# A change to a kernel

A Trainium2 kernel in Tile for eight cores. Each change is traced through the code before it is run; then its result is given, and at the end why.

## The inputs

From the reference program:

~~~python
D_MODEL = 1024
BATCH = 1
SEQ = 512
DEPTH = 1
CHUNK = 64
EPS = 1e-6
HG_HEADS = 8
HG_DK = 128
HG_DV = D_MODEL // HG_HEADS
HG_WIDTH_K = HG_HEADS * HG_DK
HG_WIDTH_V = HG_HEADS * HG_DV
GDN_QK_HEADS = 8
GDN_V_HEADS = 16
GDN_DK = 128
GDN_DV = 128
GDN_WIDTH_K = GDN_QK_HEADS * GDN_DK
GDN_WIDTH_V = GDN_V_HEADS * GDN_DV
CONV_K = 4
D_FF = 2816
IN_SIZES = (HG_WIDTH_K, HG_WIDTH_K, HG_WIDTH_V, HG_WIDTH_V,
            GDN_WIDTH_K, GDN_WIDTH_K, GDN_WIDTH_V, GDN_V_HEADS, GDN_V_HEADS, GDN_WIDTH_V,
            D_MODEL, D_MODEL)
IN_WIDTH = sum(IN_SIZES)
kernel_name = "hgrn2_gdn_gated_macaron_block"
_drawn_inputs = setup_float32
def setup_float32(seed: int = 0) -> dict:
    key = jax.random.key(0)
    ks = jax.random.split(key, 20)
    f32 = jnp.float32
    L = DEPTH
    def dense(k, shape):
        return jax.random.normal(k, shape, f32) * shape[-2] ** -0.5
    def gain(k, shape):
        return 1.0 + 0.05 * jax.random.normal(k, shape, f32)
    A = jax.random.uniform(ks[8], (L, GDN_V_HEADS), f32, 1.0, 16.0)
    dt = jnp.exp(jax.random.uniform(ks[9], (L, GDN_V_HEADS), f32, math.log(1e-3), math.log(1e-1)))
    dt_bias = dt + jnp.log(-jnp.expm1(-dt))
    return {
        "x": jax.random.normal(ks[0], (BATCH, SEQ, D_MODEL), f32),
        "ffn1_norm": gain(ks[1], (L, D_MODEL)),
        "ffn1_w_in": dense(ks[2], (L, D_MODEL, 2 * D_FF)),
        "ffn1_w_out": dense(ks[3], (L, D_FF, D_MODEL)),
        "mix_norm": gain(ks[4], (L, D_MODEL)),
        "w_in": dense(ks[5], (L, D_MODEL, IN_WIDTH)),
        "hgrn_lb_logits": 0.5 * jax.random.normal(ks[6], (L + 1, HG_WIDTH_K), f32),
        "hgrn_out_norm": gain(ks[7], (L, HG_DV)),
        "gdn_conv_w": 0.5 * jax.random.normal(ks[10], (L, CONV_K, 2 * GDN_WIDTH_K + GDN_WIDTH_V), f32),
        "gdn_a_log": jnp.log(A),
        "gdn_dt_bias": dt_bias,
        "gdn_out_norm": gain(ks[11], (L, GDN_DV)),
        "w_branch_hgrn": dense(ks[12], (L, HG_WIDTH_V, D_MODEL)),
        "w_branch_gdn": dense(ks[13], (L, GDN_WIDTH_V, D_MODEL)),
        "w_out": dense(ks[14], (L, D_MODEL, D_MODEL)),
        "ffn2_norm": gain(ks[15], (L, D_MODEL)),
        "ffn2_w_in": dense(ks[16], (L, D_MODEL, 2 * D_FF)),
        "ffn2_w_out": dense(ks[17], (L, D_FF, D_MODEL)),
        "final_norm": gain(ks[18], (D_MODEL,)),
    }
def setup_float32(seed=0):
    import zlib
    import numpy as np
    out = dict(_drawn_inputs(seed))
    spreads = {}
    factors = {'hgrn_lb_logits': 3.155, 'hgrn_out_norm': 3.602, 'gdn_out_norm': 3.592, 'ffn2_norm': 3.122}
    for name, (base, spread) in spreads.items():
        noise = np.random.default_rng([zlib.crc32(name.encode()), seed]).standard_normal(out[name].shape)
        drawn = base * np.exp(spread * noise) if base else spread * noise
        out[name] = __import__('jax').numpy.asarray(drawn.astype(out[name].dtype))
    for name, factor in factors.items():
        out[name] = (out[name] * factor).astype(out[name].dtype)
    return out
def setup_inputs():
    return {k: jnp.asarray(v).astype(jnp.bfloat16) for k, v in setup_float32(0).items()}
~~~

## The kernel

This version passes the check below. Parts that the changes do not touch are left out, as marked.

~~~python
import numpy as np
import ml_dtypes
from concourse import mybir, bass
F32 = mybir.dt.float32
BF = mybir.dt.bfloat16
AF = mybir.ActivationFunctionType
OP = mybir.AluOpType
AX = ("core_a", "core_b", "hbm")
G8 = [list(range(8))]
HALF = 256
NL = 7
OFF = dict(hq=0, hf=1024, hi=2048, hg=3072, gq=4096, gk=5120, gv=6144, ga=8192, gb=8208, gz=8224,
           gh=10272, gg=11296)
# ... lines 14 to 25 left out
def _consts():
    i = np.arange(128)
    P, T = np.meshgrid(i, i, indexing="ij")
# ... lines 29 to 62 left out
class Sched:
    def __init__(self, slots):
        self.free = {}
        self.slots = {k: [0.0] * n for k, n in slots.items()}
        self.live = []
        self.dma = 0.0
        self.n = 0
    def spawn(self, gen, prio=0, t=0.0):
        self.n += 1
        st = dict(g=gen, prio=prio, t=t, join=0.0, eng=None, n=self.n)
        self.live.append(st)
        self.step(st)
    def step(self, st):
        prev, self.cur = getattr(self, "cur", None), st
# ... lines 77 to 80 left out
        self.cur = prev
    def now(self):
        return self.cur["t"]
    def exchange(self, ev, dur):
        t = max(self.now() + 0.6, self.dma)
        self.dma = t + dur
        ev.t = self.dma + 1.3
    def est(self, st):
# ... lines 89 to 93 left out
        eng, dur, acq, rel, par = r
# ... lines 95 to 103 left out
    def run(self):
        while self.live:
# ... lines 106 to 119 left out
            t, st = min(((t, st) for t, st in c if t <= t0 + 0.08), key=lambda q: (q[1]["prio"], q[0], q[1]["n"]))
            eng, dur, acq, rel, par = st["req"]
# ... lines 122 to 133 left out
def S(eng, dur, acq=(), rel=(), par=False):
    return (eng, dur, (acq,) if isinstance(acq, str) else acq, (rel,) if isinstance(rel, str) else rel, par)
def pe(n, cols):
    return n * max(cols, 64) * 0.00046
def dv(n, x=1):
    return 0.08 + n / 960 / x
def ac(n):
    return 0.1 + n / 1200
def kernel(tc, ins, outs):
    nc = tc.nc
    carr, coff = _consts()
    cdram = nc.inline_tensor(carr, name="kconsts")
    pid = nc.sync.partition_id()
    NSEM = 2 * (3 + 1 + 3 + 1 + 1 + 3 + 1)
    with tc.sbuf_pool(name="per", bufs=1) as per, \
            tc.sbuf_pool(name="wk", bufs=2) as wk, \
            tc.psum_pool(name="ps", bufs=1) as ps:
        def P(shape, dt, name):
            return per.tile(shape, dt, name=name)
        def W(shape, dt, name, bufs=2):
            return wk.tile(shape, dt, name=name, tag=name, bufs=bufs)
        def MM(name="mm"):
            return ps.tile([128, 512], F32, name=name, tag="mm", bufs=2)
        def MX(shape, name="mx", dt=F32, tag="mx", bufs=4):
            return ps.tile(shape, dt, name=name, tag=tag, bufs=bufs)
        act = nc.scalar.activation
        V = nc.vector
        PE = nc.tensor
        PL = nc.gpsimd
        HB = HALF + 4
        rh1 = [[P([128, 8, HALF], BF, f"rha{h}{m}") for m in range(3)] for h in range(2)]
        rh2 = ro = rh1
        rx1 = [P([128, 8, HB], BF, f"rx1{h}") for h in range(2)]
        rx2 = rx1
# ... lines 168 to 170 left out
        rf = [t[:].rearrange("p r (b f) -> p r b f", b=2) for t in ryf]
        allr = [t[:] for hh in (rh1,) for l in hh for t in l] + [t[:] for l in (rx1, ryf) for t in l]
        with tc.collective(replica_groups=G8, shared_outs=allr, sems=NSEM) as cc:
            semi = [0]
            def bcast(dst, src, pat):
                s = cc.sems[semi[0]]
                semi[0] += 1
                inc = cc.remote_dma_broadcast_einops(dst, src, remote_sem=s, repeat=pat)
                cc.wait_inc(s, inc, acquire=[dst])
            dma = nc.sync.dma_start
            chain = []
            def cdma(depth=3, **kw):
                i = nc.sync.dma_start(**kw)
                if len(chain) >= depth:
                    tc.add_manual_dep(i.ins, chain[-depth].ins.name,
# ... lines 186 to 191 stand in the diff
            dma(out=xt[:, 0, :], in_=xv[:, 0, :])
            dma(out=xt[:, 1, :], in_=xv[:, 1, :])
            C = P([128, carr.shape[1]], BF, "C")
            dma(out=C[:, 0:256], in_=cdram[:, 0:256])
            def cst(k):
                o, n = coff[k]
# ... lines 198 to 204 stand in the diff
            def load_win(dst, src, ld):
                sv = src[0, :, :].rearrange("(k p) c -> p k c", p=128)
                for k0 in (0, 4):
                    ld(out=dst[:, k0:k0 + 4, 0:352], in_=sv[:, k0:k0 + 4, bass.ds(pid * 352, 352)])
                    ld(out=dst[:, k0:k0 + 4, 352:704], in_=sv[:, k0:k0 + 4, bass.ds(pid * 352 + 2816, 352)])
            load_win(W1, ins["ffn1_w_in"], dma)
# ... lines 211 to 214 left out
            def load_wout(name):
                t = wo
                sv = ins[name][0, :, :].rearrange("(r q) c -> q r c", r=8)
                for m in range(2):
                    cdma(out=t[:, 4 * m:4 * m + 4, 0:2, :],
                         in_=sv[0:256, 4 * m:4 * m + 4, :].rearrange("(p m) r c -> p r m c", m=2))
# ... lines 221 to 262 stand in the diff
                PL.tensor_scalar(out=dst, in0=src, scalar1=mult, scalar2=add, op0=OP.mult, op1=OP.add)
                PL.tensor_tensor(out=dst, in0=dst, in1=mhalf[:, 0:n], op=OP.pow)
            gcol1 = P([128, 8], F32, "gcol1")
            vc = P([128, 31], F32, "vc")
            gnc = P([128, 3], F32, "gnc")
            diag = P([128, 4, 4, 128], BF, "diag")
            bcs = P([128, 260], F32, "bcs")
            lbB = P([128, 128], F32, "lbB")
            nea = P([128, 2], F32, "nea")
            dtb = bcs[:, 258:260]
# ... lines 273 to 275 left out
            u1 = [P([128, 8, HALF], BF, f"u1{h}") for h in range(2)]
            hid = [[P([128, HALF], BF, f"hid{h}{m}") for m in range(3)] for h in range(2)]
            xoT = P([128, 512], BF, "xoT")
            h1 = P([128, 512], F32, "h1")
            u2 = u3 = u1
            xc = P([128, 4, 3 + 512], BF, "xc")
# ... lines 282 to 285 left out
            hfm = P([128, 4, 128], F32, "hfm")
            gab = P([128, 4, 4], F32, "gab")
            Sh = P([128, 128], BF, "Sh")
            Sg = P([128, 2, 128], BF, "Sg")
            kh = P([128, 4, 128], BF, "kh")
            khT = P([128, 4, 128], BF, "khT")
            gg_ = P([128, 4, 2], BF, "gg_")
            beta = P([128, 4, 2], F32, "beta")
            hbeta = P([128, 4, 2], F32, "hbeta")
# ... lines 295 to 297 left out
            kqT = P([128, 4, 256], BF, "kqT")
# ... lines 299 to 303 left out
            wTt = P([128, 4, 2, 128], BF, "wTt")
# ... lines 305 to 322 left out
            gm3 = cst("gmask").rearrange("p (l t) -> p l t", l=7)
            sched = Sched(dict(mm=2, mx=4, po=2, st=2, ft=2, pre=2, hg=2, fin=2, sc=3))
            E = {}
            def ev(*k):
# ... lines 327 to 332 stand in the diff
                yield S("PE", 0.1, "mx")
                pt = MX([128, 32], "ptn", BF)
                PE.transpose(pt[:, 0:8], rows[0:8, :], ident[0:8, 0:8])
                yield S("DVE", 0.1, (), "mx")
                V.tensor_copy(out=gcol1[:], in_=pt[:, 0:8])
# ... lines 338 to 354 stand in the diff
                act(nea[:], bcs[:, 256:258], AF.Exp)
                yield S("DVE", 1.4)
                V.tensor_scalar(out=lbB[:], in0=lbB[:], scalar1=1.0, scalar2=None, op0=OP.add)
                V.reciprocal(lbB[:], lbB[:])
                V.tensor_scalar(out=nea[:], in0=nea[:], scalar1=-1.0, scalar2=None, op0=OP.mult)
                for tl in range(4):
                    yield S("DVE", 0.5)
                    for j in range(4):
                        c = 13 + tl * 4 + j
                        V.tensor_scalar(out=diag[:, tl, j, :], in0=ident, scalar1=vc[:, c:c + 1], scalar2=None,
                                        op0=OP.mult)
                fire("small")
            def g_xown():
                yield S("PE", 0.3, "mx")
                p = MX([128, 512], "pxo", BF)
                for b in range(4):
                    PE.transpose(p[:, b * 128:(b + 1) * 128], xo[:, b, :], ident)
                yield S("DVE", 0.35, (), "mx")
                V.tensor_copy(out=xoT[:], in_=p[:])
            def g_xprep(h):
# ... lines 375 to 392 left out
                for k2 in range(2):
# ... lines 394 to 404 left out
                    else:
                        yield S("ACT", 1.4, (), "mx", par=True)
                        for kk in range(4, 8):
                            act(u1[h][:, kk, :], p[:, kk - 4, :], AF.Copy, scale=gcol1[:, kk:kk + 1])
                yield "J"
                fire("u1", h)
            def wcols(Wt, k, base, m):
# ... lines 412 to 448 stand in the diff
                n = 0
                for m in range(3):
                    pm = 128 if m < 2 else 96
                    yield ev(key, "hid", h, m)
                    yield S("PE", pe(8, HALF), "mm" if m == 0 else ())
# ... lines 454 to 459 left out
            def g_send(h, gc, dst, key):
# ... lines 461 to 470 left out
                for i in range(2):
                    PE.matmul(p[:, i:i + 1], lhsT=sq[:, i * 128:(i + 1) * 128], rhs=ones[:, 0:1],
                              start=True, stop=True)
                yield S("DVE", 0.1, (), "mx")
                V.tensor_scalar(out=hb[:, HALF:HB].bitcast(F32), in0=p[:], scalar1=1.0 / 1024, scalar2=1e-6 / 8,
                                op0=OP.mult, op1=OP.add)
# ... lines 477 to 483 stand in the diff
                V.tensor_reduce(out=ss[:], in_=src[:, :, HALF:HB].bitcast(F32).rearrange("p r b -> p b r"),
                                axis=mybir.AxisListType.X, op=OP.add)
                yield S("POOL", 0.7)
                PL.tensor_tensor(out=ss[:], in0=ss[:], in1=mhalf[:, 0:2], op=OP.pow)
                yield S("DVE", 0.35)
                dg = W([128, 2, 128], BF, "dg")
                V.tensor_mul(dg[:], ident.unsqueeze(1).broadcast_to([128, 2, 128]),
                             ss[:].unsqueeze(2).broadcast_to([128, 2, 128]))
                yield S("PE", 0.12, "mx")
                p = MX([128, HALF], "prs")
                PE.matmul(p[:], lhsT=ones, rhs=dg[:].rearrange("p a b -> p (a b)"), start=True, stop=True)
# ... lines 495 to 504 stand in the diff
                yield from g_ffn_out(h, wo, rh1, "f1", box)
# ... lines 506 to 521 stand in the diff
                for k in range(8):
                    PE.matmul(p[:, 0:HALF], lhsT=Wm[:, k, col:col + 128], rhs=u2[h][:, k, :], start=k == 0,
                              stop=k == 7)
# ... lines 525 to 533 left out
            def g_projt(h):
# ... lines 535 to 548 left out
                fire("pt", h)
            def g_conv_in(h):
                yield ev("u", 1, h)
                sl = slice(3 + h * HALF, 3 + (h + 1) * HALF)
# ... lines 553 to 560 stand in the diff
                yield ev("u", 1, h)
                yield S("PE", pe(8, HALF), "mm")
                p = fm_mm(h, wcol["hq"])
                yield from g_silu(qT[:, hslice(h)], p, HALF, "mm", ("qT", h))
            def g_projb(h):
                yield ev("u", 1, h)
                for i in range(2):
# ... lines 568 to 575 left out
                    sched.spawn(g_silu(G2[:, 2 * h + i, :], p[:, 0:384], 384, "mm", ("G2", 2 * h + i)), 5, sched.now())
                for j, n in enumerate(("gh", "gg")):
                    yield S("PE", pe(8, HALF), "mm")
                    p = fm_mm(h, wcol[n])
                    yield S("ACT", 0.32, (), "mm", par=True)
# ... lines 581 to 630 stand in the diff
                for j in range(2):
                    if j:
                        yield S("PE", 0.25, "mx")
                    p = MX([128, 512], "pE")
                    PE.matmul(p[:], lhsT=lf[:, b, :], rhs=mall[:, j * 512:(j + 1) * 512], start=True, stop=True)
# ... lines 636 to 650 left out
                SC = W([128, 8, 128], BF, "SC", 3)
                for j in range(2):
                    yield S("PE", 0.25, "mx")
                    p = MX([128, 4, 128], "pS")
                    for i in range(4):
                        l = j * 4 + i
                        PE.matmul(p[:, i, :], lhsT=KD[:, l, :] if l < 7 else khT[:, b, :],
                                  rhs=QD[:, l, :] if l < 7 else q, start=True, stop=True)
                    yield S("DVE", 0.6, (), "mx", par=True)
# ... lines 660 to 668 stand in the diff
                yield "J"
                hst[b] = (SC, kd2, Q7, e7)
                fire("sc", b)
            def g_gdn(b):
                yield ev("xc", b // 2)
# ... lines 674 to 682 left out
                ss = W([128, 2], F32, "css", 4)
# ... lines 684 to 691 left out
                V.tensor_scalar(out=kq[:, b, 128:256], in0=s2[:, b, 0:128], scalar1=ss[:, 0:1], scalar2=None,
                                op0=OP.mult)
                V.tensor_scalar(out=kq[:, b, 0:128], in0=s2[:, b, 128:256], scalar1=ss[:, 1:2], scalar2=None,
                                op0=OP.mult)
                yield S("PE", 0.15, "mx")
# ... lines 697 to 708 stand in the diff
                gbf = gb[:].rearrange("p a b -> p (a b)")
                yield S("PE", 0.06, "mx")
                pc = MX([128, 4], "pgc")
                PE.matmul(pc[:, 0:2], lhsT=tri, rhs=gg_[:, b, :], start=True, stop=True)
                PE.matmul(pc[:, 2:4], lhsT=msuf, rhs=gg_[:, b, :], start=True, stop=True)
# ... lines 714 to 777 left out
            def g_inv(b):
                yield ev("A", b)
                A, kbe = gst[b]
                T = W([128, 2, 128], BF, "T", 4)
                U = Ufin[:, b]
                for l in range(NL):
# ... lines 784 to 797 left out
                    pu = MX([128, 2, n], "pU")
                    for hh in range(2):
                        if l == 0:
                            PE.matmul(pu[:, hh, :], lhsT=ident, rhs=ident, start=True, stop=False)
                            PE.matmul(pu[:, hh, :], lhsT=ident, rhs=Z[:, hh, :], start=False, stop=True)
                        else:
# ... lines 804 to 815 stand in the diff
                        for hh in range(2):
                            if l == 0:
                                PE.matmul(pt[:, hh, :], lhsT=ident, rhs=ident, start=True, stop=False)
                                PE.matmul(pt[:, hh, :], lhsT=Z[:, hh, :], rhs=ident, start=False, stop=True)
                            else:
                                PE.matmul(pt[:, hh, :], lhsT=ident, rhs=hv(T[:, hh, :], m, False), start=True,
# ... lines 822 to 833 stand in the diff
                    yield S("PE", pe(2, 128), "mx")
# ... lines 835 to 842 stand in the diff
                yield ev("sc", b)
                if b:
                    yield ev("st", b - 1)
                SC, kd2, Q7, e7 = hst[b]
                yield S("PE", pe(4, 128), "mx")
                pv = MX([128, 2, 128], "pvn")
                for hh in range(2):
# ... lines 850 to 858 stand in the diff
                          skip_group_check=True)
                if b > 0:
                    PE.matmul(po[:, 0, :], lhsT=Q7[:], rhs=Sh[:], start=False, stop=True, skip_group_check=True)
                    for hh in range(2):
                        PE.matmul(po[:, 1 + hh, :], lhsT=qe[:, b, hh, :], rhs=Sg[:, hh, :], start=False, stop=True,
                                  skip_group_check=True)
                for l in range(8):
                    PE.matmul(po[:, 0, :], lhsT=SC[:, l, :], rhs=vh[:, b, :], start=False, stop=True,
                              skip_group_check=True)
                yield "J"
                if b < 3:
                    yield S("PE", pe(2, 128), "mx")
                    pS = MX([128, 2, 128], "pSg")
                    for hh in range(2):
                        PE.matmul(pS[:, hh, :], lhsT=kend[:, b, hh, :], rhs=vn[:, hh, :], start=True, stop=True)
                    yield S("DVE", 0.42, (), "mx", par=True)
                    for hh in range(2):
                        if b == 0:
                            V.tensor_copy(out=Sg[:, hh, :], in_=pS[:, hh, :])
# ... lines 878 to 884 stand in the diff
                sched.spawn(g_fin(b, po), 1, sched.now() + 0.15)
                if b < 3:
# ... lines 887 to 893 stand in the diff
                        V.scalar_tensor_tensor(out=Sh[:], in0=Sh[:], scalar=e7[:], in1=pS[:], op0=OP.mult, op1=OP.add)
                    yield "J"
                fire("st", b)
            def g_fin(b, po):
# ... lines 898 to 900 left out
                ss = W([128, 3], F32, "fss", 2)
# ... lines 902 to 927 left out
            def g_tail(h):
                sl = hslice(h)
# ... lines 930 to 964 left out
                yield S("PE", pe(8, HALF), "mm")
                p = MM("pow")
                for r in range(8):
                    PE.matmul(p[:, 0:HALF], lhsT=wout[:, r, :], rhs=ry[h][:, r, :], start=r == 0, stop=r == 7)
                yield S("DVE", dv(HALF), (), "mm")
# ... lines 970 to 977 stand in the diff
                V.scalar_tensor_tensor(out=h1[:, sl], in0=box[0][:, 0:HALF], scalar=0.25, in1=h1[:, sl], op0=OP.mult,
                                       op1=OP.add)
                yield S("ACT", 0.35, par=True)
                sq = W([128, HALF], BF, "sq")
                act(sq[:], h1[:, sl], AF.Square)
# ... lines 983 to 988 left out
                pt = MX([128, 2, 128], "pft", BF)
# ... lines 990 to 1005 left out
                yield ev("rf", h)
                yield S("DVE", 0.15)
                ss = W([128, 2], F32, "ssf")
                V.tensor_reduce(out=ss[:], in_=rf[h][:, :, :, 128:130].bitcast(F32).rearrange("p r b o -> p b (r o)"),
                                axis=mybir.AxisListType.X, op=OP.add)
# ... lines 1011 to 1023 stand in the diff
            with tc.manual_schedule(engines={EN.PE, EN.Activation, EN.DVE, EN.Pool}):
                sp = sched.spawn
                sp(g_gcol(), 0, 3.0)
# ... lines 1027 to 1033 stand in the diff
                    sp(g_f1out(h), -1 + 0.1 * h)
# ... lines 1035 to 1041 stand in the diff
                    sp(g_projb(h), 6 + h)
                for b in range(4):
                    sp(g_gdn(b), 2 + 0.1 * b)
                    sp(g_pre(b), 2 + 0.1 * b)
                    sp(g_inv(b), 1 + 0.1 * b)
# ... lines 1047 to 1051 left out
~~~

## The check

Each version is built for the chip and then run in the instruction-level simulator with its race detector on. The run must end, and the outputs must be finite and agree with the reference within bounds. A version can fail by a data race, a semaphore race, a deadlock, NaN or inf, wrong values, a read of memory that it has not written, or a refusal by the build. The simulator fills memory that was never written with NaN and refuses most reads of bytes that still belong to an earlier tile. Tile gives a tile its slot at its first write; tiles of one tag take their slots in the order in which the code first writes them, while other ready work may be reordered; a deadlock over slots is found when the kernel is built. The race detector takes semaphore waits and drains, with what follows from them, as order. Queue order serves between TensorE's matmuls and transposes, except in the row-tile case below; on another engine it does not order a compute instruction's write after an earlier compute instruction's read, whatever the distance. It also counts as data races, when nothing orders them, two engines on one PSUM bank and 32-partition quadrant, reads included; two matmuls from different row tiles of one tiling mode into one bank and quadrant; and two Pool instructions in which different Q7 cores both read or both write the same 16 partitions, the cores being counted from each operand's start partition. A wait on an engine's compute instruction covers its earlier compute instructions. Most reads of SBUF or PSUM bytes last written under another tensor's name are refused, padding included.

## Change 1, to the kernel above

~~~diff
--- before.py
+++ after.py
@@ -186,6 +186,7 @@
                                       mybir.DependencyInfo(mybir.DependencyClass.Sync, mybir.DependencyReason.DATA),
                                       reason="bound the DMA queue")
                 chain.append(i)
+                return i
             x = ins["x"]
             xt = P([128, 4, 1024], BF, "xt")
             xv = x[0, :, :].rearrange("(b p) c -> p b c", p=128)
@@ -198,7 +199,7 @@
                 return C[:, o:o + n]
             ident = cst("ident")
             ones = cst("ones")
-            rows = P([31, 128], BF, "rows")
+            rows = P([29, 128], BF, "rows")
             dma(out=rows[0:8, :], in_=ins["ffn1_norm"][0, :].rearrange("(k c) -> k c", c=128))
             W1 = P([128, 8, 704], BF, "W1")
             W2 = W1
@@ -221,42 +222,47 @@
                 cdma(out=t[0:96, :, 2, :], in_=sv[256:352, :, :])
                 return t
             wo1 = load_wout("ffn1_w_out")
-            rv = P([1, 260], BF, "rv")
-            dma(out=rows[8:9, :], in_=ins["mix_norm"][0:1, bass.ds(pid * 128, 128)])
-            dma(out=rows[9:10, :], in_=ins["ffn2_norm"][0:1, bass.ds(pid * 128, 128)])
-            dma(out=rows[10:11, :], in_=ins["final_norm"][:].rearrange("(a c) -> a c", a=1))
-            dma(out=rows[11:12, :], in_=ins["hgrn_out_norm"][0:1, :])
-            dma(out=rows[12:13, :], in_=ins["gdn_out_norm"][0:1, :])
+            rv = P([1, 388], BF, "rv")
             cw = ins["gdn_conv_w"]
-            dma(out=rows[13:17, :], in_=cw[0, :, bass.ds(pid * 128, 128)])
-            dma(out=rows[17:21, :], in_=cw[0, :, bass.ds(pid * 128 + 1024, 128)])
-            dma(out=rows[21:25, :], in_=cw[0, :, bass.ds(pid * 256 + 2048, 128)])
-            dma(out=rows[25:29, :], in_=cw[0, :, bass.ds(pid * 256 + 2176, 128)])
-            for j in range(2):
-                for i in range(2):
-                    dma(out=rows[29 + j:30 + j, i * 64:(i + 1) * 64],
-                        in_=ins["gdn_out_norm"][0:1, :].rearrange("o (v j) -> o j v", j=2)[:, j, :])
-            lbl = ins["hgrn_lb_logits"]
-            dma(out=rv[:, 0:128], in_=lbl[0:1, :])
-            dma(out=rv[:, 128:256], in_=lbl[1:2, :])
-            dma(out=rv[:, 256:258], in_=ins["gdn_a_log"][:, :])
-            dma(out=rv[:, 258:260], in_=ins["gdn_dt_bias"][:, :])
+            small = [
+                lambda: dma(out=rows[8:9, :], in_=ins["mix_norm"][0:1, bass.ds(pid * 128, 128)]),
+                lambda: dma(out=rows[11:12, :], in_=ins["hgrn_out_norm"][0:1, :]),
+                lambda: dma(out=rows[13:17, :], in_=cw[0, :, bass.ds(pid * 128, 128)]),
+                lambda: dma(out=rows[17:21, :], in_=cw[0, :, bass.ds(pid * 128 + 1024, 128)]),
+                lambda: dma(out=rows[21:25, :], in_=cw[0, :, bass.ds(pid * 256 + 2048, 128)]),
+                lambda: dma(out=rows[25:29, :], in_=cw[0, :, bass.ds(pid * 256 + 2176, 128)]),
+                lambda: dma(out=rv[:, 0:256], in_=ins["hgrn_lb_logits"][:, :].rearrange("(o a) b -> o (a b)", o=1)),
+                lambda: dma(out=rv[:, 256:258], in_=ins["gdn_a_log"][:, :]),
+                lambda: dma(out=rv[:, 258:260], in_=ins["gdn_dt_bias"][:, :]),
+                lambda: dma(out=rv[:, 260:388], in_=ins["gdn_out_norm"][0:1, :]),
+                lambda: dma(out=rows[9:10, :], in_=ins["ffn2_norm"][0:1, bass.ds(pid * 128, 128)]),
+                lambda: dma(out=rows[10:11, :], in_=ins["final_norm"][:].rearrange("(a c) -> a c", a=1)),
+            ]
             Wm = P([128, 8, 1540], BF, "Wm")
             wv = ins["w_in"][0, :, :].rearrange("(k p) c -> p k c", p=128)
             segs = [("hf", 128), ("hi", 128), ("ga", 2), ("gb", 2), ("gk", 128), ("gq", 128), ("gv", 256),
                     ("hq", 128), ("hg", 128), ("gz", 256), ("gh", 128), ("gg", 128)]
             wcol, o = {}, 0
+            late = []
             for n, w in segs:
                 wcol[n] = o
-                cdma(out=Wm[:, :, o:o + w], in_=wv[:, :, bass.ds(pid * w + OFF[n], w)])
+                a = dict(out=Wm[:, :, o:o + w], in_=wv[:, :, bass.ds(pid * w + OFF[n], w)])
+                if n in ("hg", "gz", "gh", "gg"):
+                    late.append(a)
+                else:
+                    cdma(2, **a)
+                    for _ in range(2):
+                        if small:
+                            small.pop(0)()
+                if n == "gq":
+                    cdma(2, out=C[:, 256:], in_=cdram[:, 256:])
                 o += w
-            cdma(out=C[:, 256:], in_=cdram[:, 256:])
             wbh = P([128, 8, 128], BF, "wbh")
-            cdma(out=wbh[:], in_=ins["w_branch_hgrn"][0, :, :].rearrange("(k p) c -> p k c", p=128))
+            late.append(dict(out=wbh[:], in_=ins["w_branch_hgrn"][0, :, :].rearrange("(k p) c -> p k c", p=128)))
             wbg = P([128, 8, 2, 128], BF, "wbg")
-            cdma(out=wbg[:], in_=ins["w_branch_gdn"][0, :, :].rearrange("(r p j) c -> p r j c", p=128, j=2))
+            late.append(dict(out=wbg[:], in_=ins["w_branch_gdn"][0, :, :].rearrange("(r p j) c -> p r j c", p=128, j=2)))
             wout = P([128, 8, 128], BF, "wout")
-            cdma(out=wout[:], in_=ins["w_out"][0, :, :].rearrange("(k p) c -> p k c", p=128))
+            late.append(dict(out=wout[:], in_=ins["w_out"][0, :, :].rearrange("(k p) c -> p k c", p=128)))
             mhalf = P([128, 16], F32, "mhalf")
             PL.memset(mhalf[:], -0.5)
             def rsq(dst, src, mult, add, n):
@@ -327,6 +333,15 @@
                 return E.setdefault(k, Ev())
             def fire(*k):
                 ev(*k).t = sched.now()
+            def freer():
+                return "ACT" if sched.free.get("ACT", 0) <= sched.free.get("DVE", 0) else "DVE"
+            def cp(eng, out, src, scale=None):
+                if eng == "ACT":
+                    act(out, src, AF.Copy, scale=1.0 if scale is None else scale)
+                elif scale is None:
+                    V.tensor_copy(out=out, in_=src)
+                else:
+                    V.tensor_scalar(out=out, in0=src, scalar1=scale, scalar2=None, op0=OP.mult)
             def hslice(h):
                 return slice(h * HALF, (h + 1) * HALF)
             def g_gcol():
@@ -338,17 +353,22 @@
             def g_small():
                 yield S("PE", 0.1, "mx")
                 pt2 = MX([128, 32], "ptn2", BF)
-                PE.transpose(pt2[:, 0:31], rows[:, :], ident[0:31, 0:31])
+                PE.transpose(pt2[:, 0:29], rows[:, :], ident[0:29, 0:29])
                 yield S("DVE", 0.3, (), "mx")
-                V.tensor_copy(out=vc[:], in_=pt2[:, 0:31])
+                V.tensor_copy(out=vc[:, 0:29], in_=pt2[:, 0:29])
                 V.tensor_scalar(out=gnc[:, 0:1], in0=vc[:, 11:12], scalar1=0.5, scalar2=None, op0=OP.mult)
-                V.tensor_scalar(out=gnc[:, 1:3], in0=vc[:, 29:31], scalar1=0.5, scalar2=None, op0=OP.mult)
                 fire("vc")
                 yield S("PE", 0.2, "mx")
-                pb = MX([128, 260], "pbc")
-                PE.matmul(pb[:], lhsT=ones[0:1, :], rhs=rv[:, :], start=True, stop=True)
+                pb = MX([128, 262], "pbc")
+                PE.matmul(pb[:, 0:260], lhsT=ones[0:1, :], rhs=rv[:, 0:260], start=True, stop=True)
+                gn = rv[:, 260:388].rearrange("o (v j) -> o j v", j=2)
+                for j in range(2):
+                    for i in range(2):
+                        PE.matmul(pb[64 * i:64 * i + 64, 260 + j:261 + j], lhsT=gn[:, j, :], rhs=ones[0:1, 0:1],
+                                  start=True, stop=True, skip_group_check=True)
                 yield S("DVE", 0.8, (), "mx")
-                V.tensor_copy(out=bcs[:], in_=pb[:])
+                V.tensor_copy(out=bcs[:], in_=pb[:, 0:260])
+                V.tensor_scalar(out=gnc[:, 1:3], in0=pb[:, 260:262], scalar1=0.5, scalar2=None, op0=OP.mult)
                 V.tensor_sub(lbB[:], bcs[:, 128:256], bcs[:, 0:128])
                 yield S("ACT", 0.4)
                 act(lbB[:], lbB[:], AF.Exp)
@@ -412,37 +432,49 @@
                 if m == 2:
                     return Wt[:, k, base + 256:base + 352]
                 return Wt[:, k, base:base + 256].rearrange("p (c j) -> p c j", j=2)[:, :, m]
-            def g_act(h, m, pa, pb, rcv, key):
+            def g_act(h, m, pa, pb, rcv, key, rs):
                 pm = 128 if m < 2 else 96
-                yield S("ACT", ac(HALF), "ft")
+                if rs is not None:
+                    yield ev("rs", 2, h)
+                    yield S("DVE", dv(HALF), ("ft", "st"), "mm")
+                    an = W([128, 512], F32, "st")[:, 0:HALF]
+                    V.tensor_mul(an[0:pm, :], pa[0:pm, 0:HALF], rs[0][0:pm, :])
+                    a = an[0:pm, :]
+                else:
+                    a = pa[0:pm, 0:HALF]
+                yield S("ACT", ac(HALF), "ft" if rs is None else ())
                 t = W([128, HALF], F32, "ft")
-                act(t[0:pm, :], pa[0:pm, 0:HALF], AF.Tanh, scale=0.5)
-                yield S("DVE", dv(HALF), (), "mm")
+                act(t[0:pm, :], a, AF.Tanh, scale=0.5)
+                yield S("DVE", dv(HALF), (), "mm" if rs is None else "st")
                 s = W([128, HALF], BF, "fs")
-                V.scalar_tensor_tensor(out=s[0:pm, :], in0=t[0:pm, :], scalar=1.0, in1=pa[0:pm, 0:HALF],
-                                       op0=OP.add, op1=OP.mult)
+                V.scalar_tensor_tensor(out=s[0:pm, :], in0=t[0:pm, :], scalar=1.0, in1=a, op0=OP.add, op1=OP.mult)
+                if rs is not None:
+                    yield S("DVE", dv(HALF, 2))
+                    V.tensor_mul(s[0:pm, :], s[0:pm, :], rs[0][0:pm, :])
                 yield ev(key, "pb", h, m)
                 yield S("DVE", dv(HALF), (), ("mx", "ft"))
                 V.tensor_mul(hid[h][m][0:pm, :], s[0:pm, :], pb[0][0:pm, 0:HALF])
                 yield S("POOL", 0.1)
                 bcast(rcv[h][m][:], hid[h][m][:], "R p f -> S p R f")
                 sched.exchange(ev(key, "hid", h, m), 1.46)
-            def g_ffn_in(h, u, Wt, rcv, key, uev):
+            def g_ffn_in(h, u, Wt, rcv, key, uev, rs=None):
                 yield uev
                 for m in range(3):
                     pm = 128 if m < 2 else 96
-                    yield S("PE", pe(8, HALF), "mm")
-                    pa = MM("pa")
                     for k in range(8):
-                        PE.matmul(pa[0:pm, 0:HALF], lhsT=wcols(Wt, k, 0, m), rhs=u[:, k, :],
-                                  start=k == 0, stop=k == 7)
+                        if k % 4 == 0:
+                            yield S("PE", pe(4, HALF), () if k else "mm")
+                        if k == 0:
+                            pa = MM("pa")
+                        PE.matmul(pa[0:pm, 0:HALF], lhsT=wcols(Wt, k, 0, m), rhs=u(k), start=k == 0, stop=k == 7)
                     pb = []
-                    sched.spawn(g_act(h, m, pa, pb, rcv, key), -2, sched.now() + 0.15)
-                    yield S("PE", pe(8, HALF), "mx")
-                    pb.append(MX([128, 512], "pb"))
+                    sched.spawn(g_act(h, m, pa, pb, rcv, key, rs), sched.cur["prio"] - 1, sched.now() + 0.15)
                     for k in range(8):
-                        PE.matmul(pb[0][0:pm, 0:HALF], lhsT=wcols(Wt, k, 352, m), rhs=u[:, k, :], start=k == 0,
-                                  stop=k == 7)
+                        if k % 4 == 0:
+                            yield S("PE", pe(4, HALF), () if k else "mx")
+                        if k == 0:
+                            pb.append(MX([128, 512], "pb"))
+                        PE.matmul(pb[0][0:pm, 0:HALF], lhsT=wcols(Wt, k, 352, m), rhs=u(k), start=k == 0, stop=k == 7)
                     ev(key, "pb", h, m).t = sched.now() + 0.15
                 fire(key, "indone", h)
             def g_ffn_out(h, wo, rcv, key, box):
@@ -477,7 +509,7 @@
                 yield S("POOL", 0.1)
                 bcast(dst[:].bitcast(F32), hb[:].bitcast(F32), "R p f -> S p R f")
                 sched.exchange(ev("x", key, h), 1.48)
-            def g_recv(h, src, u, key):
+            def g_rs(h, src, key, box):
                 yield ev("x", key, h)
                 yield S("DVE", 0.15)
                 ss = W([128, 2], F32, "ssr")
@@ -495,10 +527,15 @@
                 yield S("ACT", 0.3, (), "mx")
                 rb = W([128, HALF], BF, "rb")
                 act(rb[:], p[:], AF.Copy)
-                for q in range(2):
-                    yield S("DVE", 0.84)
-                    for k in range(4 * q, 4 * q + 4):
-                        V.tensor_mul(u[:, k, :], src[:, k, 0:HALF], rb[:])
+                box.append(rb)
+                fire("rs", key, h)
+            def g_recv(h, src, u, key):
+                box = []
+                yield from g_rs(h, src, key, box)
+                for q in range(4):
+                    yield S("DVE", 0.42)
+                    for k in range(2 * q, 2 * q + 2):
+                        V.tensor_mul(u[:, k, :], src[:, k, 0:HALF], box[0][:])
                 fire("u", key, h)
             def g_f1out(h):
                 box = []
@@ -506,16 +543,25 @@
                 yield ev("vc")
                 sl = hslice(h)
                 yield S("DVE", dv(HALF), (), "mm")
-                V.scalar_tensor_tensor(out=h1[:, sl], in0=box[0][:, 0:HALF], scalar=0.25, in1=xoT[:, sl], op0=OP.mult,
-                                       op1=OP.add)
+                i = V.scalar_tensor_tensor(out=h1[:, sl], in0=box[0][:, 0:HALF], scalar=0.25, in1=xoT[:, sl],
+                                           op0=OP.mult, op1=OP.add)
+                gate.append(i)
                 fire("f1out", h)
                 yield from g_send(h, 8, rx1[h], 1)
+            gate = []
             def g_reload():
                 yield ev("f1", "indone", 0)
                 yield ev("f1", "indone", 1)
-                load_win(W2, ins["ffn2_w_in"], cdma)
                 yield ev("f1out", 0)
                 yield ev("f1out", 1)
+                for n, a in enumerate(late):
+                    i = cdma(2, **a)
+                    if n < 2:
+                        tc.add_manual_dep(i.ins, gate[1].ins.name,
+                                          mybir.DependencyInfo(mybir.DependencyClass.Sync,
+                                                               mybir.DependencyReason.DATA),
+                                          reason="after the first ffn's exchanges")
+                load_win(W2, ins["ffn2_w_in"], cdma)
                 load_wout("ffn2_w_out")
             def fm_mm(h, col):
                 p = MM("pf")
@@ -553,8 +599,9 @@
                 for tl, col in enumerate([wcol["gq"], wcol["gk"], wcol["gv"], wcol["gv"] + 128]):
                     yield S("PE", pe(8, HALF), "mm")
                     p = fm_mm(h, col)
-                    yield S("ACT", 0.32, (), "mm", par=True)
-                    act(xc[:, tl, sl], p, AF.Copy)
+                    e = freer()
+                    yield S(e, 0.33, (), "mm", par=True)
+                    cp(e, xc[:, tl, sl], p)
                 yield "J"
                 fire("xc", h)
             def g_hq(h):
@@ -581,50 +628,47 @@
                     act(tg[:, j, hslice(h)], p, AF.Tanh, scale=0.5)
                 yield "J"
                 fire("tg", h)
-            def g_prep():
-                yield ev("pt", 0)
-                yield ev("pt", 1)
+            def g_prep(h):
+                s = slice(2 * h, 2 * h + 2)
+                yield ev("pt", h)
                 yield ev("small")
-                yield S("ACT", 0.1)
-                act(beta[:], gab[:, :, 2:4], AF.Tanh, scale=0.5)
-                yield S("DVE", 0.4)
-                z = W([128, 4, 2], F32, "z", 1)
-                a = W([128, 4, 2], F32, "za", 1)
-                V.tensor_tensor(out=z[:], in0=gab[:, :, 0:2], in1=dtb.unsqueeze(1).broadcast_to([128, 4, 2]), op=OP.add)
+                z = W([128, 2, 2], F32, "z", 2)
+                a = W([128, 2, 2], F32, "za", 2)
+                yield S("DVE", 0.25)
+                V.tensor_tensor(out=z[:], in0=gab[:, s, 0:2], in1=dtb.unsqueeze(1).broadcast_to([128, 2, 2]), op=OP.add)
                 V.scalar_tensor_tensor(out=a[:], in0=z[:], scalar=-1.0, in1=z[:], op0=OP.mult, op1=OP.max)
-                V.tensor_scalar(out=beta[:], in0=beta[:], scalar1=0.5, scalar2=0.5, op0=OP.mult, op1=OP.add)
-                V.tensor_scalar(out=hbeta[:], in0=beta[:], scalar1=0.5, scalar2=None, op0=OP.mult)
-                yield S("ACT", 0.65, ("st", "st"))
+                yield S("ACT", 0.55, "st")
+                e2 = W([128, 2, 2, 128], F32, "st", 2)
+                act(e2[:, 0], hfm[:, s, :], AF.Exp, scale=-1.0)
+                act(beta[:, s, :], gab[:, s, 2:4], AF.Tanh, scale=0.5)
                 act(a[:], a[:], AF.Exp, scale=-1.0)
-                ea = W([128, 512], F32, "st", 2)
-                eb = W([128, 512], F32, "st", 2)
-                act(ea[:], hfm[:].rearrange("p a b -> p (a b)"), AF.Exp, scale=-1.0)
-                yield S("DVE", 0.65)
-                V.tensor_mul(eb[:].rearrange("p (a b) -> p a b", a=4), ea[:].rearrange("p (a b) -> p a b", a=4),
-                             lbB[:].unsqueeze(1).broadcast_to([128, 4, 128]))
-                yield S("ACT", 3.9)
+                yield S("DVE", 0.55)
+                V.tensor_mul(e2[:, 1], e2[:, 0], lbB[:].unsqueeze(1).broadcast_to([128, 2, 128]))
+                V.tensor_scalar(out=beta[:, s, :], in0=beta[:, s, :], scalar1=0.5, scalar2=0.5, op0=OP.mult,
+                                op1=OP.add)
+                V.tensor_scalar(out=hbeta[:, s, :], in0=beta[:, s, :], scalar1=0.5, scalar2=None, op0=OP.mult)
+                yield S("ACT", 1.95)
                 act(a[:], a[:], AF.Ln, bias=1.0)
-                act(ea[:], ea[:], AF.Ln, bias=1.0)
-                act(eb[:], eb[:], AF.Ln, bias=1.0)
-                yield S("DVE", 0.8, (), ("st", "st"))
+                act(e2[:], e2[:], AF.Ln, bias=1.0)
+                yield S("DVE", 0.6, (), "st")
                 V.scalar_tensor_tensor(out=z[:], in0=z[:], scalar=0.0, in1=a[:], op0=OP.max, op1=OP.add)
-                V.tensor_mul(gg_[:], z[:], nea[:].unsqueeze(1).broadcast_to([128, 4, 2]))
-                fire("gg")
-                V.tensor_sub(lf[:].rearrange("p a b -> p (a b)"), eb[:], ea[:])
-                yield S("ACT", 0.55)
-                act(hfm[:], lf[:], AF.Exp)
-                yield S("DVE", 0.35)
-                V.tensor_scalar(out=kh[:], in0=hfm[:], scalar1=-1.0, scalar2=1.0, op0=OP.mult, op1=OP.add)
-                yield S("PE", 0.25, "mx")
-                p = MX([128, 4, 128], "pkt", BF)
-                for i in range(4):
-                    PE.transpose(p[:, i, :], kh[:, i, :], ident)
-                yield S("ACT", 0.5, (), "mx")
-                act(khT[:], p[:], AF.Copy)
-                fire("kh")
+                V.tensor_mul(gg_[:, s, :], z[:], nea[:].unsqueeze(1).broadcast_to([128, 2, 2]))
+                fire("gg", h)
+                V.tensor_sub(lf[:, s, :], e2[:, 1], e2[:, 0])
+                yield S("ACT", 1.6)
+                act(hfm[:, s, :], lf[:, s, :], AF.Exp)
+                yield S("DVE", 0.25)
+                V.tensor_scalar(out=kh[:, s, :], in0=hfm[:, s, :], scalar1=-1.0, scalar2=1.0, op0=OP.mult, op1=OP.add)
+                yield S("PE", 0.15, "mx")
+                p = MX([128, 2, 128], "pkt", BF)
+                for i in range(2):
+                    PE.transpose(p[:, i, :], kh[:, 2 * h + i, :], ident)
+                yield S("ACT", 0.3, (), "mx")
+                act(khT[:, s, :], p[:], AF.Copy)
+                fire("kh", h)
             hst = {}
             def g_hgrn(b):
-                yield ev("kh")
+                yield ev("kh", b // 2)
                 yield ev("qT", b // 2)
                 yield S("PE", 0.25, ("hg", "sc", "mx"))
                 Et = W([128, 8, 128], BF, "E")
@@ -660,9 +704,9 @@
                     V.tensor_mul(SC[:, j * 4:(j + 1) * 4, :].rearrange("p a b -> p (a b)"),
                                  p[:].rearrange("p a b -> p (a b)"), hmask[:, j * 512:(j + 1) * 512])
                 yield S("DVE", 0.4, (), "hg")
-                kd2 = W([128, 128], BF, "kd2", 4)
+                kd2 = W([128, 128], BF, "kd2", 3)
                 V.tensor_mul(kd2[:], ke[:], kh[:, b, :])
-                Q7 = W([128, 128], BF, "Q7", 4)
+                Q7 = W([128, 128], BF, "Q7", 3)
                 V.tensor_mul(Q7[:], Et[:, 7, :], q)
                 e7 = W([128, 1], F32, "e7", 4)
                 V.tensor_copy(out=e7[:], in_=Et[:, 7, 127:128])
@@ -697,12 +741,13 @@
                 pt = MX([128, 256], "pqk", BF)
                 for j in range(2):
                     PE.transpose(pt[:, j * 128:(j + 1) * 128], kq[:, b, j * 128:(j + 1) * 128], ident)
-                yield S("ACT", 0.3, (), "mx")
-                act(kqT[:, b, :], pt[:], AF.Copy)
+                e = freer()
+                yield S(e, 0.33, (), "mx")
+                cp(e, kqT[:, b, :], pt[:])
                 fire("kqT", b)
             gst = {}
             def g_pre(b):
-                yield ev("gg")
+                yield ev("gg", b // 2)
                 yield S("DVE", 0.2, "pre")
                 gb = W([128, 2, 128], BF, "gb")
                 V.tensor_copy(out=gb[:], in_=gg_[:, b, :].unsqueeze(2).broadcast_to([128, 2, 128]))
@@ -804,12 +849,13 @@
                             PE.matmul(pu[:, hh, :], lhsT=ident, rhs=hv(U[:, hh, :], m, True), start=True, stop=False)
                             PE.matmul(pu[:, hh, :], lhsT=T[:, hh, :], rhs=hv(Z[:, hh, :], m, True), start=False,
                                       stop=True)
-                    yield S("ACT", 0.1 + n / 600, (), "mx", par=True)
+                    e = freer()
+                    yield S(e, 0.1 + n / 550, (), "mx", par=True)
                     if l == 0:
-                        act(U, pu[:], AF.Copy)
+                        cp(e, U, pu[:])
                     else:
-                        act(U.rearrange("p h (c r j) -> p h c r j", r=2, j=m)[:, :, :, 1, :],
-                            pu[:].rearrange("p h (c j) -> p h c j", j=m), AF.Copy)
+                        cp(e, U.rearrange("p h (c r j) -> p h c r j", r=2, j=m)[:, :, :, 1, :],
+                           pu[:].rearrange("p h (c j) -> p h c j", j=m))
                     if l < NL - 1:
                         yield S("PE", pe(4, n), "mx")
                         pt = MX([128, 2, n], "pT")
@@ -822,12 +868,13 @@
                                           stop=False)
                                 PE.matmul(pt[:, hh, :], lhsT=Z[:, hh, :], rhs=hv(T[:, hh, :], m, False), start=False,
                                           stop=True)
-                        yield S("DVE", dv(2 * n), (), "mx", par=True)
+                        e = freer()
+                        yield S(e, 0.1 + n / 550, (), "mx", par=True)
                         if l == 0:
-                            V.tensor_copy(out=T[:], in_=pt[:])
+                            cp(e, T[:], pt[:])
                         else:
-                            V.tensor_copy(out=T[:].rearrange("p h (c r j) -> p h c r j", r=2, j=m)[:, :, :, 0, :],
-                                          in_=pt[:].rearrange("p h (c j) -> p h c j", j=m))
+                            cp(e, T[:].rearrange("p h (c r j) -> p h c r j", r=2, j=m)[:, :, :, 0, :],
+                               pt[:].rearrange("p h (c j) -> p h c j", j=m))
                     yield "J"
                 yield ev("bv", b)
                 if b > 0:
@@ -835,8 +882,9 @@
                     pw = MX([128, 2, 128], "pw")
                     for hh in range(2):
                         PE.matmul(pw[:, hh, :], lhsT=kbe[:, hh, :], rhs=U[:, hh, :], start=True, stop=True)
-                    yield S("ACT", 0.3, (), "mx")
-                    act(wTt[:, b], pw[:], AF.Copy)
+                    e = freer()
+                    yield S(e, 0.33, (), "mx")
+                    cp(e, wTt[:, b], pw[:])
                 fire("inv", b)
             def g_out(b):
                 yield ev("inv", b)
@@ -850,9 +898,10 @@
                     PE.matmul(pv[:, hh, :], lhsT=Ufin[:, b, hh, :], rhs=bv[:, b, hh, :], start=True, stop=b == 0)
                     if b > 0:
                         PE.matmul(pv[:, hh, :], lhsT=wTt[:, b, hh, :], rhs=Sg[:, hh, :], start=False, stop=True)
-                yield S("DVE", dv(256), (), "mx", par=True)
+                e = freer()
+                yield S(e, dv(256), (), "mx", par=True)
                 vn = W([128, 2, 128], BF, "vn")
-                V.tensor_copy(out=vn[:], in_=pv[:])
+                cp(e, vn[:], pv[:])
                 yield S("PE", 0.16 + pe(11, 128), "po")
                 po = MX([128, 3, 128], "po", tag="po", bufs=2)
                 PE.matmul(po[:].rearrange("p a b -> p (a b)"), lhsT=zero[:], rhs=C[:, 0:384], start=True, stop=True,
@@ -878,7 +927,7 @@
                         else:
                             V.scalar_tensor_tensor(out=Sg[:, hh, :], in0=Sg[:, hh, :], scalar=gend[:, b, hh:hh + 1],
                                                    in1=pS[:, hh, :], op0=OP.mult, op1=OP.add)
-                yield S("PE", pe(2, 128), (), "sc")
+                yield S("PE", pe(2, 128))
                 for hh in range(2):
                     PE.matmul(po[:, 1 + hh, :], lhsT=QKL[:, b, hh, :], rhs=vn[:, hh, :], start=False, stop=True,
                               skip_group_check=True)
@@ -887,7 +936,7 @@
                     yield S("PE", pe(1, 128), "mx")
                     pS = MX([128, 128], "pSh")
                     PE.matmul(pS[:], lhsT=kd2[:], rhs=vh[:, b, :], start=True, stop=True)
-                    yield S("DVE", 0.25, (), "mx", par=True)
+                    yield S("DVE", 0.25, (), ("mx", "sc"), par=True)
                     if b == 0:
                         V.tensor_copy(out=Sh[:], in_=pS[:])
                     else:
@@ -970,8 +1019,9 @@
                 V.scalar_tensor_tensor(out=h1[:, sl], in0=p[:, 0:HALF], scalar=0.5, in1=h1[:, sl], op0=OP.mult,
                                        op1=OP.add)
                 yield from g_send(h, 9, rx2[h], 2)
-                yield from g_recv(h, rx2[h], u3[h], 2)
-                yield from g_ffn_in(h, u3[h], W2, rh2, "f2", ev("u", 2, h))
+                rs = []
+                sched.spawn(g_rs(h, rx2[h], 2, rs), sched.cur["prio"] - 1)
+                yield from g_ffn_in(h, lambda k: rx2[h][:, k, 0:HALF], W2, rh2, "f2", ev("x", 2, h), rs)
                 box = []
                 yield from g_ffn_out(h, wo, rh2, "f2", box)
                 yield S("DVE", dv(HALF), (), "mm")
@@ -1011,13 +1061,10 @@
                 yield S("POOL", 0.7)
                 PL.tensor_tensor(out=ss[:], in0=ss[:], in1=mhalf[:, 0:2], op=OP.pow)
                 for i in range(2):
-                    yield S("DVE" if i == 0 else "ACT", 1.0, par=True)
+                    yield S("DVE", 0.45)
                     ob = W([128, 8, 128], BF, "E", 2)
-                    if i == 0:
-                        V.tensor_scalar(out=ob[:], in0=rf[h][:, :, i, 0:128], scalar1=ss[:, i:i + 1], scalar2=None,
-                                        op0=OP.mult)
-                    else:
-                        act(ob[:], rf[h][:, :, i, 0:128], AF.Copy, scale=ss[:, i:i + 1])
+                    V.tensor_scalar(out=ob[:], in0=rf[h][:, :, i, 0:128], scalar1=ss[:, i:i + 1], scalar2=None,
+                                    op0=OP.mult)
                     t0 = (2 * h + i) * 128
                     dma(out=outs[0][0, t0:t0 + 128, :], in_=ob[:].rearrange("p r c -> p (r c)"))
             EN = mybir.EngineType
@@ -1027,7 +1074,7 @@
                 sp(g_xprep(0), 0, 4.0)
                 sp(g_xprep(1), 2, 11.5)
                 for h in range(2):
-                    sp(g_ffn_in(h, u1[h], W1, rh1, "f1", ev("u1", h)), h, 9.0)
+                    sp(g_ffn_in(h, lambda k, h=h: u1[h][:, k, :], W1, rh1, "f1", ev("u1", h)), h, 9.0)
                 sp(g_xown(), 5, 12.0)
                 sp(g_small(), 4, 22.0)
                 for h in range(2):
@@ -1035,7 +1082,8 @@
                     sp(g_recv(h, rx1[h], u2[h], 1), -1 + 0.1 * h)
                     sp(g_projt(h), h)
                 sp(g_reload())
-                sp(g_prep(), 0)
+                for h in range(2):
+                    sp(g_prep(h), h)
                 for h in range(2):
                     sp(g_conv_in(h), 2 + h)
                     sp(g_hq(h), 3 + h)
~~~

### Trace

1. Hunks in order.
- `cdma` returns `i`.
- `rows` 31→29; `rv` 260→388; small loads are interleaved with `Wm` segments; `hg,gz,gh,gg,wbh,wbg,wout` go to `late`; `C[:, 256:]` loads earlier.
- New `freer`, `cp`.
- `g_small`: 29-row transpose, four 64-column matmuls into `pb[.., 260:262]`, `gnc[:, 1:3]` from PSUM.
- `g_act`/`g_ffn_in`: optional late norm `rs`, tag `st`, half-size PE chunks.
- `g_recv` split into `g_rs` plus the multiply.
- `g_f1out` records `gate`; `g_reload` issues `late`.
- `g_conv_in`, `g_gdn`, `g_inv`, `g_out`: evacuations choose ACT or DVE.
- `g_prep(h)` by half; events `gg`, `kh` keyed by half.
- `kd2`, `Q7` bufs 4→3, `sc` released later.
- `g_tail` multiplies from `rx2`; the final scaling is all DVE; spawns follow.

2. Small loads. Segments not late: hf, hi, ga, gb, gk, gq, gv, hq, so 8 × 2 = 16 pops for 12 entries; `if small` guards the rest. Rows written: 0:8, 8, 9, 10, 11, 13:17, 17:21, 21:25, 25:29.
Row 12 was `gdn_out_norm` and is now absent from the list. The transpose reads `rows[:, :]`, all 29 rows, so does row 12 get written?

3. Row 12 in full. The old lines had `dma(out=rows[12:13, :], in_=ins["gdn_out_norm"][0:1, :])`, and this line is removed. The new list holds `rows[11:12, :]`, then `rows[13:17, :]`; the later entries are `rows[9:10, :]` and `rows[10:11, :]`. `gdn_out_norm` goes only to `rv[:, 260:388]`. No memset of `rows` is printed. Between its creation and `dma(out=rows[0:8, :], ...)` no line is left out; the left-out stretch at 211 to 214 sits by `load_win` and the head of `load_wout`, with `wo` used next; it is not shown to touch `rows`. The other left-out stretches belong mostly to other functions or to tile declarations.

4. The first reader of row 12 is `PE.transpose(pt2[:, 0:29], rows[:, :], ident[0:29, 0:29])`. Its input is `rows` partitions 0 to 28, 128 columns each. Partition 12 holds 256 bytes that no printed line writes. The earlier `rows[0:8, :]` transpose in `g_gcol` is clean.
The simulator fills unwritten memory with NaN. A PE transpose moves data through the array against identity. Whether or not a NaN would spread to other columns, the operand itself covers unwritten bytes, and a read of unwritten memory can be a failure by the check. Column 12 of `vc` would receive it through `V.tensor_copy(out=vc[:, 0:29], in_=pt2[:, 0:29])`. Printed uses of `vc` are 11 and 13 to 28, so the value may be dead, but the read is not.

5. Could `rows[12]` have been filled through an earlier tile's bytes? `rows` is `P(...)`, a tile of its own name in a pool with `bufs=1`. Most reads of bytes last written under another name are refused, so leftovers are not to be counted on either. The read happens on every core and on every schedule, because `sp(g_small(), 4, 22.0)` is unconditional.

6. The remaining `g_small` change. `gn = rv[:, 260:388]` viewed `o j v` gives `lhsT` [1, 64], step 2; outputs at partitions 0 and 64, columns 260 and 261. Old `rows[29+j, i*64+v]` = norm[2v+j]; new `pb[64i+v, 260+j]` = the same. All four contract over partition 0, so one row tile; the Trainium skill's PSUM page says `first_mm` clears bits and not data, so columns 0:260 survive. Closed by `start=True, stop=True` on each.
`gnc[:, 1:3]` is now written after `fire("vc")`, but the value chain to the outputs runs through `g_prep`, which waits `ev("small")`.

7. Late weights. Is `Wm` column `hg` written in emission before `g_projb(0)`? `g_reload` waits `f1out` 0 and 1; `g_projb(0)` waits `u,1,0`. That event comes after `g_send`, an exchange of about 3.4 µs and a `g_recv` of over 3 µs beyond `f1out(0)`. `g_projt(0)`, `g_conv_in(0)` and `g_hq(0)` have better priority than 6, adding several µs of PE time, while `g_f1out(1)` has priority -0.9. The order is likely but rests on the left-out `run` lines.
`gate[1]` exists by then, since both `f1out` events follow the append. The SP loads wait on a DVE instruction that needs none of them, so no cycle.

8. Late norm. `an = pa*rs`, `s = (tanh(an/2)+1)*an`, then `s*rs*pb`: the two factors of the norm are both applied. `rx2[h][:, k, 0:HALF]` is received under `ev("x", 2, h)`. Two `pa` can wait on `rs` with both `mm` slots held; `g_rs` needs only one `mx` of four, with two held by `pb`, so it advances. `st` is released after the last read of `a`.

9. `g_prep(h)`: `e2` is [128,2,2,128] F32, 2048 B, the size of the old `st` tile. `e2[:, 0]` is written by ACT and `e2[:, 1]` by DVE before `act(e2[:], e2[:], AF.Ln, bias=1.0)`. The printed waiters use `b // 2`.
`kd2`, `Q7`: three bufs, and `sc` (3 slots) is released after the `pSh` matmul, the last reader of `kd2`. Closed.

10. `cp` on either engine has SBUF destinations and one PSUM source; the operands keep the former shapes. `ob` on DVE takes a [128,1] scalar, legal. Space: `rv` adds 256 B and two 256 B buffers go, so there is no growth.

11. Ranking. The certain fault is step 4: `rows` row 12 lost its only writer while the 29-row transpose still reads it. It is met in `g_small`, early and on every core. The late-weight order in step 7 is only a possibility and comes later. The forecast is a refusal for reading never-written memory; a NaN report is the nearest alternative if the simulator only carries the fill along.

Verdict before the run: it reads memory that it has not written, or goes out of bounds (chance of passing: 4 in 100).

### Result

The version produced NaN or inf.

~~~text
concourse.bass_interp.WorkerFailure: Worker process crashed during simulation: 1 (exit code 1), 2 (exit code 1), 3 (exit code 1), 4 (exit code 1), 5 (exit code 1), 7 (exit code 1)
Worker 1 raised bass_rust.NonfiniteError: ptn2_418 has 128 nan elements, 3.4482758620689653%
(The other workers' errors are in this exception's `raised`, and on stderr.)
~~~

## Trying a fix

Steps 3 and 4 found this fault. Worker 1's "ptn2_418 has 128 nan elements, 3.4482758620689653%" is one column of the 29 in `pt2[:, 0:29]`, which fits row 12 of `rows`. The repair restores that row's writer before the transpose.

~~~diff
--- before.py
+++ after.py
@@ -228,4 +228,5 @@
                 lambda: dma(out=rows[8:9, :], in_=ins["mix_norm"][0:1, bass.ds(pid * 128, 128)]),
                 lambda: dma(out=rows[11:12, :], in_=ins["hgrn_out_norm"][0:1, :]),
+                lambda: dma(out=rows[12:13, :], in_=ins["gdn_out_norm"][0:1, :]),
                 lambda: dma(out=rows[13:17, :], in_=cw[0, :, bass.ds(pid * 128, 128)]),
                 lambda: dma(out=rows[17:21, :], in_=cw[0, :, bass.ds(pid * 128 + 1024, 128)]),
~~~

All 29 rows then have a writer ahead of `g_small`, so the transpose finds no unwritten bytes. The list grows to 13 entries against 16 pops, so every load is still issued, and no tile grows. The remaining risk is a second fault that the NaN hid: the emission order of the late weights against `g_projb`, or the four small matmuls into `pb`. Both look sound from the printed lines, though the first rests on left-out scheduler code. Chance of passing: 85 in 100.

The patched version passed the check.

The run confirms that row 12's missing writer was what failed; the patched version was not run on a chip. The patch cures the read by supplying the bytes. It gives up part of the change's saving: a second load of `gdn_out_norm` comes back, for a column of `vc` that no printed line uses. Another place to mend was the row layout, closing the gap and renumbering `c = 13 + tl * 4 + j` with it.

## Why change 1 failed

The deciding rules are the NaN fill, from the check, and the nonfinite report on the transpose's output, from the message. Before the change, row 12's own load protected the whole-tile transpose. The objection is the checker's: on a chip the stale row would land in column 12 of `vc`, for which no printed line has a use (not run).

The trace in hindsight. The cause was right, but the predicted symptom was not. Steps 2 to 4 decided it. Step 11 is false in its forecast of "a refusal for reading never-written memory"; the NaN report that it named as the nearest alternative is what came. Step 4's open question, whether NaN spreads to other columns, is settled for the simulator: one column in 29. Step 7's late-weight order rested on the left-out `run` lines; the patched version keeps that code and passes. Step 3 judged left-out lines 211 to 214 by their surroundings.

To carry over. When a change removes one load into a tile that is filled row by row, list the rows still written against the range the next whole-tile read covers; in this simulator a missing row came out as NaN in the transpose's output rather than as a refused read.
